# A change to a kernel

A Trainium2 kernel in Tile. Each change is traced through the code before it is run; then its result is given, and at the end why.

## The inputs

From the reference program:

~~~python
D_MODEL = 1024
BATCH = 1
SEQ = 1024
DEPTH = 2
GRID_W = 64
CTX_LEN = 256
HEAD_DIM = 64
A_Q_HEADS = 8
A_KV_HEADS = 2
A_GROUP = A_Q_HEADS // A_KV_HEADS
A_WINDOW = 128
A_BLOCK = 128
B_HEADS = 4
NA_ROWS = 8
NA_COLS = 16
C_CHANNELS = 256
C_CONV_WIDTH = 31
A_Q_W = A_Q_HEADS * HEAD_DIM
A_KV_W = A_KV_HEADS * HEAD_DIM
B_W = B_HEADS * HEAD_DIM
MIX_WIDTH = A_Q_W + B_W + C_CHANNELS
IN_WIDTH = A_Q_W + 2 * A_KV_W + 3 * B_W + 2 * C_CHANNELS
OFF_AQ = 0
OFF_AK = OFF_AQ + A_Q_W
OFF_AV = OFF_AK + A_KV_W
OFF_BQ = OFF_AV + A_KV_W
OFF_BK = OFF_BQ + B_W
OFF_BV = OFF_BK + B_W
OFF_C = OFF_BV + B_W
N_EXPERTS = 16
EXPERT_FF = 1024
EC_CAPACITY = 2
ROPE_BASE = 10000.0
LN_EPS = 1e-6
N_MOD = 6
MOD_INIT = 0.5
DEEPNORM_ALPHA = (2 * DEPTH) ** 0.25
DEEPNORM_BETA = (8 * DEPTH) ** -0.25
NEG_INF = -1e30
kernel_name = 'hybrid_diffusion_parallel_heads_ec_moe'
_drawn_inputs = setup_inputs
def setup_inputs(seed: int = 0) -> dict:
    key = jax.random.key(seed)
    ks = jax.random.split(key, 22)
    L, D = DEPTH, D_MODEL
    def nrm(k, shape, s):
        return s * jax.random.normal(k, shape, jnp.float32)
    return {
        'x': nrm(ks[0], (BATCH, SEQ, D), 1.0),
        'c': nrm(ks[1], (BATCH, D), 1.0),
        'ctx': nrm(ks[2], (BATCH, CTX_LEN, D), 1.0),
        'c_ctx': nrm(ks[3], (D,), 1.0),
        'w_mod': nrm(ks[4], (L, D, N_MOD * D), MOD_INIT * D ** -0.5),
        'b_mod': nrm(ks[5], (L, N_MOD * D), 0.02),
        'w_in': nrm(ks[6], (L, D, IN_WIDTH), D ** -0.5),
        'a_sink': nrm(ks[7], (L, A_Q_HEADS), 0.5),
        'nat_bias': nrm(ks[8], (L, B_HEADS, 2 * NA_ROWS - 1, 2 * NA_COLS - 1), 0.1),
        'conv_w': nrm(ks[9], (L, C_CONV_WIDTH, C_CHANNELS), C_CONV_WIDTH ** -0.5),
        'conv_b': nrm(ks[10], (L, C_CHANNELS), 0.02),
        'conv_ln_g': 1.0 + nrm(ks[11], (L, C_CHANNELS), 0.05),
        'conv_ln_b': nrm(ks[12], (L, C_CHANNELS), 0.02),
        'w_out': nrm(ks[13], (L, MIX_WIDTH, D), DEEPNORM_BETA * MIX_WIDTH ** -0.5),
        'ln1_g': 1.0 + nrm(ks[14], (L, D), 0.05),
        'ln1_b': nrm(ks[15], (L, D), 0.02),
        'w_router': nrm(ks[16], (L, D, N_EXPERTS), D ** -0.5),
        'w_gate': nrm(ks[17], (L, N_EXPERTS, D, EXPERT_FF), D ** -0.5),
        'w_up': nrm(ks[18], (L, N_EXPERTS, D, EXPERT_FF), D ** -0.5),
        'w_down': nrm(ks[19], (L, N_EXPERTS, EXPERT_FF, D), DEEPNORM_BETA * EXPERT_FF ** -0.5),
        'ln2_g': 1.0 + nrm(ks[20], (L, D), 0.05),
        'ln2_b': nrm(ks[21], (L, D), 0.02),
    }
def setup_inputs(seed=0):
    import zlib
    import numpy as np
    out = dict(_drawn_inputs(seed))
    spreads = {}
    factors = {'ctx': 200.0,
     'b_mod': 8.0,
     'a_sink': 200.0,
     'nat_bias': 64.0,
     'conv_b': 8.0,
     'conv_ln_g': 8.0,
     'conv_ln_b': 50.034,
     'c_ctx': 3.841}
    for name, (base, spread) in spreads.items():
        noise = np.random.default_rng([zlib.crc32(name.encode()), seed]).standard_normal(out[name].shape)
        drawn = base * np.exp(spread * noise) if base else spread * noise
        out[name] = jnp.asarray(drawn.astype(out[name].dtype))
    for name, factor in factors.items():
        out[name] = (out[name] * factor).astype(out[name].dtype)
    return out
~~~

## The kernel

This version passes the check below. Parts that the changes do not touch are left out, as marked.

~~~python
import math
import numpy as np
import concourse.bass as bass
import concourse.tile as tile
from concourse import mybir
F32 = mybir.dt.float32
F32R = mybir.dt.float32r
BF16 = mybir.dt.bfloat16
I32 = mybir.dt.int32
U32 = mybir.dt.uint32
AF = mybir.ActivationFunctionType
ALU = mybir.AluOpType
# ... lines 13 to 27 left out
def _nat_index():
    rows, cols, kr_n, kc_n = 16, 64, 8, 16
# ... lines 30 to 122 left out
class Plan:
    LAG = 0.1
    SLACK = 0.0
    def __init__(self, slack=0.0, lags=None, ported=False, **slots):
        self.ported = ported
        self.SLACK, self.lags = slack, lags or {}
        self.ops, self.slots = [], slots
    def new(self, name):
        return dict(name=name, users=[])
    def op(self, eng, cost, f, after=(), new=(), use=(), lag=None, rank=0.0, port=False):
        port = self.ported and (port or eng == "pool" and lag is None and cost > 0)
        o = dict(eng=eng, port=port, cost=cost, f=f, after=[x for x in after if x], new=list(new),
                 lag=self.lags.get(eng, self.LAG) if lag is None else lag, own=lag is None or lag <= self.LAG,
                 rank=rank, n=len(self.ops), end=None)
        for h in (*new, *use):
            h["users"].append(o)
        self.ops.append(o)
        return o
# ... lines 141 to 179 left out
class Kern:
# ... lines 181 to 184 left out
    def pool(self, name, bufs=1, psum=False, side="left"):
# ... lines 186 to 204 left out
    def split(self, hi, lo, src, hi_eng="act"):
# ... lines 206 to 210 left out
        nc.vector.tensor_tensor(lo, src, hi.bitcast(F32), op=ALU.subtract)
    def bcast_rows(self, src, n, parts=128):
# ... lines 213 to 263 left out
        ps = self.pool("adp", 1, psum=True)
# ... lines 265 to 328 left out
    def nrm(self, p, mv, n, tag):
        rs, nm = self.rstd(p, mv, n, tag)
# ... lines 331 to 338 left out
        nc.scalar.activation(x, x, AF.Identity, scale=rs, bias=nm)
        nc.gpsimd.tensor_tensor(x, x, g, op=ALU.mult)
    def p1(self, l, p, ps, vhi, vlo, W, prep_load, prep_split):
        nc = self.nc
        last = l == L - 1
        ve, ac, po, pe, sy = "dve", "act", "pool", "pe", "sync"
        eng = {ve: nc.vector, po: nc.gpsimd}
        P = Plan(slack=self.SL[l], x1=9, tp=2, pj=4, hf=3)
        load = lambda cost, f, **k: P.op(sy, cost, f, lag=2.2, **k)
        self.cnt["x1"] = self.cnt["pj"] = -1
        tiles = [8, 9] + list(range(8))
# ... lines 350 to 358 left out
        ld = []
        c, g = (1.46, 2.2) if l == 0 else (0.05, 0.0)
        mods = [P.op("mod", self.AD, lambda: None)] if l == 0 else []
        def values():
# ... lines 363 to 365 left out
            for i in range(3):
                fs = slice(i * 128, i * 128 + 128)
# ... lines 368 to 384 left out
        for n, t in enumerate(tiles):
# ... lines 386 to 390 left out
            def ld_x(q=q, ctx=ctx, row0=row0):
                q["x"] = self.rot(p, [128, D], F32, "x1", 9)
                src = (self.d["ctx"] if ctx else self.d["x"]) if l == 0 else self.s_accc if ctx else self.s_acc[l - 1]
# ... lines 394 to 403 left out
            def stats(dep, q=q, u=u):
# ... lines 405 to 408 left out
                def aggr():
                    mv = q["mv"] = self.rot(p, [128, 1, 2], F32, "mv", 10)
                    r = self.rot(p, [128, 2, 4], F32, "p1nr", 10)
                    q["rs"], q["nm"] = r[:, 0, :1], r[:, 1, :1]
# ... lines 413 to 416 left out
                def nm():
                    nc.vector.scalar_tensor_tensor(q["nm"], q["mv"][:, :, 0], -1.0, q["rs"], op0=ALU.mult, op1=ALU.mult)
# ... lines 419 to 424 left out
                return o, lambda: P.op(ve, 0.1, nm, [o], **u)
            def norm(e, dep, ns=slice(0, D), q=q, u=u):
                def f():
                    x = q["x"][:, ns]
                    if e == ve:
                        nc.vector.tensor_scalar(x, x, q["rs"], q["nm"], op0=ALU.mult, op1=ALU.add)
                    else:
                        nc.scalar.activation(x, x, AF.Identity, scale=q["rs"], bias=q["nm"])
                w = (ns.stop - ns.start) / D
                return P.op(e, (0.7 if e == ve else 1.05) * w + 0.06, f, dep, **u)
            if l > 0:
                o, nm = stats(o)
# ... lines 437 to 451 left out
                elif kind == "h":
                    z, o = nm(), []
# ... lines 454 to 458 left out
                else:
                    z = norm(ac, [nm()])
# ... lines 461 to 463 left out
                if not ctx:
                    def st_x(q=q, row0=row0):
                        nc.sync.dma_start(self.s_x[row0:row0 + 128], q["x"])
                    z = P.op(sy, 1.46, st_x, o, lag=2.2, **u)
# ... lines 468 to 472 left out
            z, nm = stats(o)
            e = ve if self.NORM[l][n] == "d" else ac
            q["n"] = norm(e, [nm(), *kept])
# ... lines 476 to 479 left out
        for gn, g in enumerate(groups):
# ... lines 481 to 483 left out
            for k in range(KC):
# ... lines 485 to 490 left out
                def mod(k=k, w=w, z=z, cond=cond):
                    z["h"] = self.rot(p, [128, 512], F32, "hf", 3)
                    nc.scalar.activation(z["h"][:, :w], z["t"][:, :w], AF.Identity, scale=self.modc[l][:, cond, 8 + k:9 + k],
# ... lines 494 to 509 left out
        for n, t in enumerate(tiles):
            hp, z, o = P.new("pj"), {}, None
            for h in range(2):
                def mm(t=t, z=z, h=h):
# ... lines 514 to 520 left out
                o = P.op(pe, 1.98, mm, [*made[t][h * 4:h * 4 + 4], *split, o], new=[] if h else [hp], use=[hp] if h else [],
# ... lines 522 to 525 left out
            P.op(ac, 0.4, put, [o], use=[hp], rank=-self.RK[l] * n)
# ... lines 527 to 529 left out
        for j in range(2):
            wl = load(1.46, lambda j=j: prep_load(j), after=[wl], rank=gr)
            ws = wl = P.op(ac, 2.2, lambda j=j: prep_split(j), [wl, made[0][0]], rank=gr)
            hp, z, o = P.new("pj"), {}, None
            for h in range(4):
                def mm(j=j, z=z, h=h):
# ... lines 536 to 542 left out
                o = P.op(pe, 1.29, mm, [*made[0], *made[1], *made[2], *made[3], ws, o], new=[] if h else [hp],
                         use=[hp] if h else [], rank=gr)
# ... lines 545 to 547 left out
            o = P.op(ac, 0.6, ev, [o], use=[hp], rank=gr)
            F["o", j] = o
        def gate():
            nc.vector.tensor_tensor(F[1], F[1], F[0], op=ALU.mult)
        o = P.op(ve, 0.62, gate, [F["o", 0], F["o", 1]], rank=gr)
# ... lines 553 to 570 left out
    def p2(self, l):
        nc = self.nc
        last = l == L - 1
# ... lines 574 to 576 left out
        hp = self.pool("h", 1)
        self.hhi = hp.tile([128, KC, NT], F32R, name="hhi")
        self.hlo = hp.tile([128, KC, NT], F32R, name="hlo")
        ps = self.pool("ps2", 1, psum=True)
# ... lines 581 to 616 left out
        ad = list(range(16, 48 - 2 * self.NAD)) if l == 0 else []
        chunks = []
        for gi, (kind, j, ct) in enumerate(todo):
# ... lines 620 to 625 left out
        def mms(c, fs):
# ... lines 627 to 629 left out
            m = -(-KC // (len(fs) + 1))
            for k in range(KC):
# ... lines 632 to 634 left out
                if fs and (k + 1) % m == 0:
                    fs.pop(0)()
            while fs:
                fs.pop(0)()
        def ev1(c):
# ... lines 640 to 650 left out
            nc.scalar.activation(f[:, :w], o[:, :w], AF.Copy, scale=0.125 if kind in ("q", "qb") else 1.0)
# ... lines 652 to 682 left out
        cols = columns()
# ... lines 684 to 687 left out
        for i in range(n + 2):
# ... lines 689 to 701 left out
            next(cols, None)
            if i % 4 == 0:
                next(cols, None)
# ... lines 705 to 717 left out
            for _ in range(0 if i >= n - 2 else 3 if i >= e0 and c["c0"] < NL else 1 if i >= e0 or c["c0"] < NL else 2):
                if taps and i >= wait:
# ... lines 720 to 722 left out
                    if f[2] is None:
# ... lines 724 to 728 left out
    NQ = 3
    ASL = 0.05, 0.0
    LAGS = dict(act=0.25, dve=0.15, pe=0.1, pool=0.1), dict(act=0.23, dve=0.22, pe=0.12, pool=0.12)
    UR = 0.0
    PS_, PST, PP = 3, 3, 4
# ... lines 734 to 740 stand in the diff
    DI = 0.65
# ... lines 742 to 748 stand in the diff
        nc = self.nc
        p = self.ep = self.pool("ea", 1, side="right")
        self.sp0 = self.pool("sp0", 1, psum=True, side="right")
        m = self.amask = p.tile([128, 384], BF16, name="amask")
        nc.gpsimd.memset(m, 0.0)
        for cm, base in ((-1, 0), (1, 256)):
            nc.gpsimd.affine_select(m, m, pattern=[[-cm, 384]], compare_op=ALU.is_ge, fill=NEG, base=base,
# ... lines 756 to 766 left out
    def early_units(self, l):
        self.units = self.make_units(l)
        items = []
        for i in range(2):
# ... lines 771 to 773 left out
            items.append(lambda u=u: [f() for f in (u["top"], *[g for _, _, g in u["rows"]])])
        return items
    def keys(self, p, name, n, src):
# ... lines 777 to 780 left out
        def load(g0=0, g1=n):
            for g in range(g0, g1):
                s = src(g)
# ... lines 784 to 788 left out
    def att_consts(self, l):
# ... lines 790 to 792 left out
        for i, cm in enumerate((1, -1)):
            m = p.tile([128, 128], BF16, name=f"bm{i}")
            nc.gpsimd.memset(m, 0.0)
            nc.gpsimd.affine_select(m, m, pattern=[[-cm, 128]], compare_op=ALU.is_ge, fill=NEG, base=0,
                                    channel_multiplier=cm)
            self.bm.append(m)
    def su_load(self, u, srcs, part):
# ... lines 800 to 802 left out
        t = u[x] = self.one(self.ep if i % self.NQ < 2 else self.ap_, [65 if part else 128, 1024], F32R,
                            f"{x}{i % self.NQ}")
# ... lines 805 to 816 left out
    def spsum(self):
        i = self.cnt["S"] = self.cnt.get("S", -1) + 1
        n = 2 if self.aps is None else 3
        p = self.sp0 if i % n < 2 else self.aps
        return p.tile([128, 512], F32, name=f"S{i % n}")
    def su_rows(self, u, sink, dst):
# ... lines 823 to 827 left out
        def neg():
            st["nm"] = p.tile([8, 128], F32R, name="nm", bufs=2)
            nc.scalar.activation(st["nm"], st["t"][:8, :128], AF.Copy, scale=-1.0)
        def put():
            nc.sync.dma_start(u["z"][64:65, :].bitcast(F32).rearrange("p (h q) -> p h q", h=8), st["nm"].bitcast(F32))
        def exp():
            st["e"] = p.tile([8, 128], F32, name="ex", bufs=2)
            nc.scalar.activation(st["e"], st["nm"].bitcast(F32), AF.Exp, bias=self.sinkc[:, sink:sink + 1])
        ops = [("pe", 0.11, turn), ("act", 0.16, neg), ("sync", 0.7, put)]
        if sink is not None:
            ops += [("act", 0.29, exp), ("sync", 0.7, lambda: nc.sync.dma_start(dst, st["e"]))]
        return ops
    def max_items(self, u, k, win, sink):
        nc = self.nc
        qs = lambda x: u["q"][:, x * 128:x * 128 + 128]
        def ctx2(s):
            st = {}
            def mm():
                st["o"] = self.spsum()
                for x in range(2):
                    nc.tensor.matmul(st["o"][:, x * 256:x * 256 + 256], qs(s + x), k(s + x)[:, NL:NT], start=True, stop=True)
            def red():
# ... lines 850 to 856 stand in the diff
        def ctx1(s):
            st = {}
            def mm():
                o = st["o"] = self.spsum()
                k0 = win(s)[0]
                nc.tensor.matmul(o[:, 0:256], qs(s), k(s)[:, NL:NT], start=True, stop=True)
                nc.tensor.matmul(o[:, 256:512], qs(s), k(s)[:, k0:k0 + 256], start=True, stop=True)
            def red():
                if s == 0:
                    alloc()
                nc.vector.reduce_max(u["m"][:, s:s + 1], st["o"][:, 0:256], axis=AX.X)
            def tab():
# ... lines 869 to 875 stand in the diff
                st["o"] = self.spsum()
                k0 = win(s)[0] + t0
                nc.tensor.matmul(st["o"][:, :w], qs(s), k(s)[:, k0:k0 + w], start=True, stop=True)
            def tab():
# ... lines 880 to 886 stand in the diff
                nc.vector.tensor_tensor(u["m"], r, self.sinkr[:, sink], op=ALU.max)
                r = u["m"]
            u["r"] = r
        u["top"] = top
        items = []
# ... lines 892 to 902 left out
    def unit(self, name, srcs, k, win, sink, tiles, pre=None, width=None, dst=None):
        u = {"tiles": tiles, "name": name, "win": width, "sink": sink, "loads": (2 * len(srcs), len(srcs))}
# ... lines 905 to 909 left out
        u["max"] = self.max_items(u, k, win, sink)
        u["rows"] = self.su_rows(u, sink, dst)
        return u
    def make_units(self, l):
        last = l == L - 1
# ... lines 915 to 938 left out
        for h in range(4):
# ... lines 940 to 945 left out
            def pre1(h=h, tb=tb):
                tb["t"] = self.rot(self.ap_, [128, TT_W], F32, "natt", 2)
                self.nc.sync.dma_start(tb["t"], self.d["natt"][l, h])
# ... lines 949 to 955 left out
            for u in range(2):
# ... lines 957 to 960 left out
                for t, (r0, r1) in enumerate(self.QR):
                    a, b = max(r0, u * 8), min(r1, u * 8 + 8)
                    if a < b:
                        j = (a - 2 * t + 6) * 64 if t < 4 else (12 + a - 2 * t + 3) * 64
                        tiles.append(dict(k=("b", h), v=2 + h, kt=t, c0=a * 64, w=(b - a) * 64, mask=None,
                                          first=False, o0=a * 64 - b0, tab=(tb, j), last=None))
                tiles[-1]["last"] = (512, self.s_o[u][4 + h // 2, r], self.s_denb[h:h + 1, b0:b0 + 512])
# ... lines 968 to 984 left out
        srcs, tiles = [], []
# ... lines 986 to 992 left out
            tiles[-1]["last"] = (256, self.s_o[2][4 + h // 2, r], self.s_denc[row:row + 1, :])
# ... lines 994 to 996 left out
    def t_score(self, u, t):
# ... lines 998 to 1001 left out
        o = self.rot(self.aps, [128, 512], F32, "ST", 3)
# ... lines 1003 to 1005 left out
        nc.tensor.matmul(o[:, :w], k2[:, sl], u["z"][:, c0:c0 + w], start=False, stop=mask is None)
        if mask is not None:
# ... lines 1008 to 1011 left out
    def t_add(self, u, t):
        w = t["w"]
        tb, j = t["tab"]
        x = self.rot(self.ap_, [128, 512], F32, "xb", 2)
        self.nc.vector.tensor_tensor(x[:, :w], t["ps"][:, :w], tb["t"][:, j:j + w], op=ALU.add)
        t["ps"] = x
    def t_exp(self, u, t):
        nc, w = self.nc, t["w"]
        t["P"] = self.rot(self.ap_, [128, 512], F32, "P", 4)
        nc.scalar.activation(t["P"][:, :w], t["ps"][:, :w], AF.Exp)
    def t_pv(self, u, t):
        nc, w, o0 = self.nc, t["w"], t["o0"]
        if t["first"]:
            u["o"] = self.rot(self.aps, [128, 512], F32, "O", 2)
        o = t["o"] = u["o"]
        nc.tensor.matmul(o[:V1, o0:o0 + w], self.v[:, t["kt"], t["v"] * V1:t["v"] * V1 + V1], t["P"][:, :w],
                         start=t["first"], stop=t["last"] is not None)
    def t_out(self, u, t):
        w = t["last"][0]
        t["os"] = self.rot(self.ap_, [128, 512], F32, "os", self.OS)
        self.nc.scalar.activation(t["os"][:V1, :w], t["o"][:V1, :w], AF.Copy)
    def t_put(self, t, eng):
        w, odst, ddst = t["last"]
        a, b = t["os"][0:64, :w], t["os"][64:65, :w]
# ... lines 1036 to 1039 left out
    def recip(self, src, outs, w, sink=None):
        nc = self.nc
        st = {}
        def load():
            for i, a in enumerate([src] + ([] if sink is None else [sink])):
                t = st[i] = self.rot(self.cp, [128, 32], F32, "rcp", 4)
                nc.sync.dma_start(t[:, :w], a)
        def out():
            t = st[0][:, :w]
            if sink is not None:
# ... lines 1050 to 1054 left out
    def conv_taps(self, l):
        nc, p = self.nc, self.cvp
        last = l == L - 1
# ... lines 1058 to 1073 left out
        def tap(st, un, ct, w, t):
# ... lines 1075 to 1080 left out
            if t == 0:
                nc.scalar.activation(y, h, AF.Identity, scale=c, bias=self.cpar[:, 0, ct:ct + 1])
            else:
                z = st["z", t] = self.rot(p, [128, 512], F32, "csq", 2)
                nc.scalar.activation(z[:, :w], h, AF.Copy, scale=c)
        def acc(st, un, ct, w, t):
            if t:
                nc.gpsimd.tensor_tensor(st["y"], st["y"], st.pop(("z", t))[:, :w], op=ALU.add)
        for un, (c0, s0, sn) in enumerate([(0, 0, NL), (512, 0, NL)] + ([] if last else [(NL, NL, NC_)])):
# ... lines 1090 to 1092 left out
            ld = [lambda ct=ct, st=st[ct], a=(un, ct, c0, w, s0, sn): load(st, *a) for ct in range(2)]
            tp = [[[lambda f=f, ct=ct, t=t, st=st[ct], a=(un, ct, w): f(st, *a, t) for f in (tap, acc)]
                   for t in range(31)] for ct in range(2)]
            lst = []
            for ct in range(2):
                lst.append((un, ct, None, [ld[ct]]))
# ... lines 1099 to 1101 left out
    def conv_ln(self, P, l, un, after):
        nc, p = self.nc, self.ap_
        un, c0, w, acc = self.cun[un]
        cp, n = self.cpar, w // 128
        ve, ac, po, pe, sy = "dve", "act", "pool", "pe", "sync"
        st = {}
        fp = 4 * w / 2400
        ps = [P.new("S") for _ in range(2)]
        def mean():
            st["mu"] = self.spsum()
            for ct in range(2):
                nc.tensor.matmul(st["mu"][:, :w], self.onesc, acc[ct], start=ct == 0, stop=ct == 1)
        def sub(ct):
            nc.vector.tensor_tensor(acc[ct], acc[ct], st["mu"][:, :w], op=ALU.subtract)
        def sq(ct):
            q = st["q", ct] = self.rot(self.cvp, [128, 512], F32, "csq", 2)
            nc.scalar.activation(q[:, :w], acc[ct], AF.Square)
# ... lines 1119 to 1138 left out
        def scale(y):
            nc.vector.tensor_tensor(y, y, st["rb"][:, :w], op=ALU.mult)
        def gate(ct):
            st["g", ct] = self.rot(self.cvp, [128, 512], F32, "csq", 2)[:, :w]
            nc.scalar.activation(st["g", ct], acc[ct], AF.Tanh)
        def silu(ct):
            nc.vector.scalar_tensor_tensor(acc[ct], st["g", ct], 1.0, acc[ct], op0=ALU.add, op1=ALU.mult)
        def shift(y, ct):
            nc.vector.tensor_scalar(y, y, cp[:, 1, ct:ct + 1], cp[:, 2, ct:ct + 1], op0=ALU.mult, op1=ALU.add)
        k = self.NR[l]
        mu = P.op(pe, 2 * fp, mean, after, new=[ps[0]], rank=k)
# ... lines 1150 to 1157 stand in the diff
        o = P.op(sy, 0.65, get, [o], lag=2.2, rank=k)
# ... lines 1159 to 1169 stand in the diff
        last = l == L - 1
        self.rawp = self.pool("raw", 1)
        self.ap_ = self.pool("att", 1)
        self.aps = self.pool("attp", 1, psum=True)
        cm = self.tc.manual_schedule()
# ... lines 1175 to 1189 left out
        self.place(p, [128, 512], F32, "P0", "P1", "P2", "P3", "xb0", "xb1", *[f"os{i}" for i in range(self.OS)])
# ... lines 1191 to 1194 left out
        def ad_load(i):
            adw[i] = self.rot(self.rawp, [128, 2, D], F32, "raw", 4)
            self.adaln_load(adw[i], l, 48 - 2 * self.NAD + 2 * i)
        def ad_red(i, f):
            f(adw[i], self.one(self.ap_, [128, D], BF16, "adk"))
        nm = 48 if last else 96
        mod = {}
        def mod_turn():
            mod["t"] = self.spsum()
            nc.tensor.transpose(mod["t"][:nm, :128], self.modc[l].rearrange("p a b -> p (a b)")[:, :nm], self.ident)
        def mod_copy():
            mod["r"] = self.one(self.ap_, [96, 128], F32, "mt")
            nc.scalar.activation(mod["r"][:nm], mod["t"][:nm, :128], AF.Copy)
        def mod_put():
            nc.sync.dma_start(self.s_mod[l, :nm], mod["r"][:nm])
        self.wraw = []
        def w_out():
            raw = self.rot(self.rawp, [128, 2, D], F32, "raw", 4)
            nc.sync.dma_start(raw, self.d["wout"][l, len(self.wraw)])
# ... lines 1214 to 1223 stand in the diff
        firsts, sunk = [], {}
        nu = len(units)
        pv = exp = None
        for k, u in enumerate(units):
            base = -self.UR * k
            H = {x: P.new(x) for x in ("q", "z", "m")}
            kind, name = u["name"]
            ld = []
            for part in range(2):
                x = "qz"[part]
                if k < 3:
                    held.append(P.op("none", 0.0, lambda: None, held[-1:], new=[H[x]], rank=1000.0))
                    ld.append(P.op("in", self.Q2 + part, lambda: None, held[-1:]) if k == 2 else held[-1])
                else:
                    extra = [P.new("nats")] if u["win"] and kind == "B" and part == 0 else []
                    H["nats"] = H.get("nats", []) + extra
                    c = max(u["loads"][part] * self.DI, (1.46, 0.73)[part]) + (2.1 if extra else 0.0)
                    ld.append(P.op(sy, c, lambda u=u, part=part: u["load"](part),
                                   new=[H[x], *extra], lag=2.2, rank=base + self.MX[l]))
            need = [kb[name]] if kind == "B" else kb[1:] if (kind, name) == ("C", 2) else []
            rows = [ld[1]]
            if k >= 2:
                prev = None
                at = units[k - 2]["at"]
                lead = len(at) - self.LG[l]
                for n, (s, item) in enumerate((s, x) for s in range(8) for x in u["max"][s]):
                    c, f, reds = item
                    gate = at[min(len(at) - 1, max(0, int(self.LG[l] + s * lead * self.PC[l] / 8)))]
                    h = P.new("S")
                    o = P.op(pe, c, f, [ld[0], *need, gate], new=[h], use=[H["q"]], rank=base + self.MX[l])
# ... lines 1254 to 1260 stand in the diff
                        dict(new=[hx], use=[hn]), dict(use=[hx], lag=2.2)]
                made = []
                for n, ((e, c, f), kw) in enumerate(zip(u["rows"], uses)):
                    dep = [o, None, ld[1], made[1] if n == 3 else None, None][n], made[n - 1] if n in (1, 2, 4) else None
                    made.append(P.op(e, c, f, dep, rank=base + self.MX[l], **kw))
                rows, sunk[name] = made[2:3], made[4:5]
            if "pre1" in u:
                H["natt"] = P.new("natt")
                tab = P.op(sy, 2.2, u["pre1"], [firsts[k - 2]], new=[H["natt"]], lag=2.2, rank=base)
            firsts.append(None)
            u["at"] = []
            for n, t in enumerate(u["tiles"]):
                w = t["w"]
                hs, hp = P.new("ST"), P.new("P")
                c = 2 * cost(w) + (0.213 if t["mask"] is not None else 0.0)
                o = P.op(pe, c, lambda u=u, t=t: self.t_score(u, t), [*ld, *rows, *need, ops[-1] if ops else None],
                         new=[hs], use=[H["q"], H["z"]], rank=base)
                ops.append(o)
                u["at"].append(o)
                firsts[k] = firsts[k] or o
# ... lines 1281 to 1298 stand in the diff
                             [o], use=[h], lag=2.2, rank=base)
                    done.setdefault(u["name"], []).append(o)
        raws = []
        if last:
            cols = []
        else:
            cols = []
            for i in range(self.NAD):
                h = P.new("raw")
# ... lines 1308 to 1314 stand in the diff
        P.op(sy, 0.65, mod_put, [o], lag=2.2)
        for c in range(4):
            n = self.WO0[l] + (0 if last else 12 * self.NAD) + self.WO[l] * c
            P.op(sy, 2.92, w_out, [ops[min(n, len(ops) - 1)]], new=[P.new("raw")])
        lane = {}
        for un, lst in enumerate(self.taps):
            w = self.cun[un][2]
            ends = []
            for ct in range(2):
                ld = acc = x = None
                i = ct if un else 0
                for _, c, t, fs in lst:
                    if c != ct:
                        continue
# ... lines 1329 to 1338 stand in the diff
            self.conv_ln(P, l, un, ends)
        self.late = []
        def rec(names, parts, fs):
            if units[-1]["name"] in names:
                self.late.append((parts, *fs))
# ... lines 1344 to 1350 stand in the diff
            rec([("A", 4 * h + i) for i in range(4)], (h,), self.recip(
                f(self.s_dena[h]), [(g * 64, g * 64 + 64, f(self.s_r[h][g * 6:g * 6 + 4])) for g in range(2)], 32,
                f(self.s_sinka[h])))
        for i in range(4):
            row = (i % 2) * 6 + 4 + i // 2
            f = lambda a: a.rearrange("(p c) -> p c", c=8)
# ... lines 1357 to 1374 left out
    def p4(self, l):
        nc, d = self.nc, self.d
        last = l == L - 1
# ... lines 1378 to 1380 left out
        ps = self.pool("p4p", 1, psum=True, side="right")
# ... lines 1382 to 1399 left out
        tiles = [(t, 0) for t in range(8)] + ([] if last else [(8, 1), (9, 1)])
# ... lines 1401 to 1403 left out
        ve, ac, po, pe, sy = "dve", "act", "pool", "pe", "sync"
        P = Plan(ported=True, ot=3, rb=3, x=2, oh=3, t1=4, po=3, hT=1, lg=2, ac=1, raw=4, w=4)
        eng = {ve: nc.vector, po: nc.gpsimd}
        tt = {ve: 1.16, po: 2.32}
        load = lambda cost, f, **k: P.op(sy, cost, f, lag=2.2, **k)
# ... lines 1409 to 1412 left out
        for c in range(4):
# ... lines 1414 to 1423 left out
            o = P.op(ac if c >= self.WD else ve, 1.8 if c >= self.WD else 1.13, hi, new=[hw[c]], use=[hr[c]], rank=self.WR[l] - self.WS[l] * c,
                     port=c < self.WD)
            W.append(P.op(ve, 2.28, lo, [o], use=[hr[c]], rank=self.WR[l] - self.WS[l] * c, port=True))
# ... lines 1427 to 1429 left out
        for parts, f, g in self.late:
            o = P.op(ve, 0.3, g, [load(0.3, f, rank=-60.0 * min(parts))], lag=2.5, port=True)
# ... lines 1432 to 1451 left out
        for i, (t, cond) in enumerate(tiles):
# ... lines 1453 to 1460 left out
            src = self.s_o[part][:, :, cs].rearrange("c p q -> p c q")
            gain, scale, shift = range(3)
            old = -self.ORD[l] * i
            H = {k: P.new(k) for k in ("ot", "rb", "x", "oh", "t1", "hT", "ac")}
            def ld_o(q=q, src=src, i=i):
                q["ot"] = self.rot(p, [128, KC, 128], F32, "ot", 3)
                k = 6 if i < 2 else KC
                nc.sync.dma_start(q["ot"][:, :k], src[:, :k])
            def ld_c(q=q, src=src):
                nc.sync.dma_start(q["ot"][:, 6:], src[:, 6:])
# ... lines 1471 to 1479 left out
            a = load(1.2, ld_o, new=[H["ot"]], rank=old)
            c = load(0.4, ld_c, use=[H["ot"]], after=[a], rank=old - 20.0) if i < 2 else a
            b = load(1.2, ld_r, new=[H["rb"]], after=late[part], rank=old)
            x = load(1.46, ld_x, new=[H["x"]], rank=old + (self.XE if i == 1 else 0.0))
            def den(q=q, i=i):
                (nc.vector if i < 2 else nc.gpsimd).tensor_tensor(q["ot"][:, 0:6], q["ot"][:, 0:6], q["rb"], op=ALU.mult)
            a = P.op(ve if i < 2 else po, 0.96 if i < 2 else 1.77, den, [a, b], use=[H["ot"], H["rb"]], rank=old, port=True)
            halves = [(0, 2), (2, 4), (4, 6), (6, 8)] if i < 2 else [(0, 8)]
            parts = []
            for k0, k1 in halves:
# ... lines 1490 to 1500 left out
                o = P.op(ve if i < self.HD[l] else ac, 0.1 + (0.5 if i < self.HD[l] else 0.85) * w, hi, [a, c] if k1 == 8 else [a], new=[H["oh"]] if k0 == 0 else [],
                         use=[H["ot"]] + ([H["oh"]] if k0 else []), rank=old, port=i < self.HD[l])
                o = P.op(el, tt[el] * w + 0.05, lo, [o], use=[H["ot"], H["oh"]], rank=old, port=True)
                parts += [o] * ((k1 - k0) // 2)
            gated, first = [], None
            hp = P.new("po")
            for n in range(2):
                o = None
                for k in range(4):
                    def mm(q=q, n=n, k=k):
# ... lines 1511 to 1518 left out
                    o = P.op(pe, 1.395, mm, [parts[k], W[k], o or first], new=[hp] if n == 0 and k == 0 else [],
                             use=[H["oh"], hw[k]] + ([hp] if n or k else []), rank=old)
                    first = first or o
                def gate(q=q, n=n, cond=cond):
                    nc.vector.tensor_tensor(q["o"][:, n], q["o"][:, n], rows[cond][0][:, n * 512:n * 512 + 512], op=ALU.mult)
                gated.append(P.op(ve, 0.7, gate, [o, lrow[cond][0], *gated[-1:]], use=[hp, hrow[cond][0]],
# ... lines 1525 to 1529 left out
            def stats(dep, q=q):
# ... lines 1531 to 1534 left out
                def aggr():
                    mv = q["mv"] = self.rot(p, [128, 1, 2], F32, "mv4", 6)
                    r = self.rot(p, [128, 2, 4], F32, "p4nr", 8)
                    q["rs"], q["nm"] = r[:, 0, :1], r[:, 1, :1]
# ... lines 1539 to 1542 left out
                u = dict(use=[hp], rank=old)
# ... lines 1544 to 1548 left out
            def sums(dep, src, hold, made, q=q):
                def sum1():
                    s5 = q["s5"] = self.rot(p, [128, 5], F32, "s5", 4)
                    nc.scalar.activation(self.one(p, [128, D], BF16, "jk4"), src(), AF.Copy, accum_out=s5[:, 0:1])
                def mean():
                    nc.scalar.activation(q["s5"][:, 1:2], q["s5"][:, 0:1], AF.Copy, scale=-1.0 / D / (made or 1.0))
                def sq():
                    nc.scalar.activation(self.one(p, [128, D], BF16, "jk4"), src(), AF.Square, bias=q["s5"][:, 1:2],
                                         accum_out=q["s5"][:, 2:3])
# ... lines 1558 to 1565 left out
                o = P.op(ac, 1.3, sq, [o], **u)
                return P.op(po, 1.5, root, [o], **u)
            def affine(dep, src, g, b, uses, q=q):
                def norm():
                    if src is not None:
                        q["t1"] = self.rot(p, [128, D], F32, "t1", 4)
                    nc.scalar.activation(q["t1"], q["t1"] if src is None else src(), AF.Identity, scale=q["s5"][:, 3:4],
# ... lines 1573 to 1575 left out
                o = P.op(ac, 1.25, norm, dep, new=[] if src is None else [H["t1"]],
                         use=[H["t1"]] if src is None else [hp], rank=old)
                u = dict(use=[H["t1"], *uses], rank=old)
                o = P.op(po, 2.36, lambda: rows_of(g, ALU.mult), [o], **u)
                return P.op(po, 2.36, lambda: rows_of(b, ALU.add), [o], **u)
            def affine_o(dep, g, b, uses, new=None, q=q):
# ... lines 1582 to 1591 left out
                u = dict(use=[hp] + uses, rank=old)
                o = P.op(ve, 1.28, f1, dep, **u)
                if new is None:
# ... lines 1595 to 1597 left out
                o1 = P.op(ve, 0.72, lambda: f3(0), [o], new=[new], lag=wait, **u)
                return [o1, P.op(ve, 0.72, lambda: f3(1), [o], use=u["use"] + [new], rank=old - 0.5, lag=wait)]
            o = []
            for n in range(2):
# ... lines 1602 to 1605 left out
                o.append(P.op(ve, 0.7, total, [gated[n], x], use=[H["x"], hp], rank=old))
            def grown(n, q=q):
# ... lines 1608 to 1610 left out
                nc.scalar.activation(q["ac"][:, ns], q["o"][:, n], AF.Copy, scale=ALPHA)
            def grown_a(q=q):
                q["ac"] = self.rot(p, [128, D], F32, "ac", 1)
                q["s5"] = self.rot(p, [128, 5], F32, "s5", 4)
                nc.scalar.activation(q["ac"], q["t1"], AF.Copy, scale=ALPHA, accum_out=q["s5"][:, 0:1])
# ... lines 1616 to 1618 left out
            if side:
                o = sums(o, lambda q=q: wide(q), hp, None)
                o = affine([o, *ln], lambda q=q: wide(q), lambda: lng, lambda: lnb, [])
                y = [P.op(ac, 1.27, grown_a, [o], new=[H["ac"]], use=[H["t1"]], rank=old)]
                o = sums(y, lambda q=q: q["t1"], H["t1"], ALPHA)
                o = affine([o, *lrow[cond][1:]], None, g, b, hrow[cond][1:])
                o = [o, o]
            else:
# ... lines 1627 to 1629 left out
                y = [P.op(ac, 0.6, lambda n=n, f=grown: f(n), [y[n]], new=[] if n else [H["ac"]],
                          use=[hp] + ([H["ac"]] if n else []), rank=old) for n in range(2)]
                o = affine_o([o, *y, *lrow[cond][1:]], g, b, hrow[cond][1:], H["t1"])
            P.op(sy, 1.46, put, y, use=[H["ac"]], lag=2.2, rank=old)
# ... lines 1634 to 1636 left out
            P.op(sy, 1.46, put2, o, use=[H["t1"]], lag=2.2, rank=old)
            c = []
            for h in range(2):
# ... lines 1640 to 1647 left out
                z = P.op(pe, 0.44, tr, [o[h]], use=[H["t1"], hp], rank=old)
                c.append(P.op(ac, 0.49, cp, [z, *c[-1:]], new=[H["hT"]] if h == 0 else [],
                              use=[hp] + ([H["hT"]] if h else []), rank=old))
# ... lines 1651 to 1655 left out
            def top(q=q):
                sm = q["sm"] = p.tile([128, 4], F32, name="sm", bufs=2)
                nc.vector.tensor_reduce(sm[:, 0:1], q["lg"][:, :NE], axis=AX.X, op=ALU.max, negate=True)
            def ex(q=q):
# ... lines 1660 to 1663 left out
            def share(q=q):
                nc.scalar.activation(q["e"], q["e"], AF.Copy, scale=q["sm"][:, 2:3])
            o = P.op(pe, self.CG if ctx else 1.75, logits, [*c, lw], new=[hl], use=[H["hT"]], rank=old)
            o = P.op(ve, 0.1, top, [o], use=[hl], rank=old)
            o = P.op(ac, 0.3, ex, [o], use=[hl], rank=old)
            o = P.op(ac, 0.25, share, [P.op(ve, 0.15, rel, [o], rank=old)], rank=old,
                     lag=2.0 if i < 7 else None)
# ... lines 1671 to 1673 left out
                nc.tensor.transpose(q["at"][:NE, :128], q["e"], self.ident)
# ... lines 1675 to 1680 left out
        P.LAG = Plan.LAG
        rounds, merge, (few, pick) = self.topk(rp, ps, aff, not last)
        self.S = {}
# ... lines 1684 to 1740 left out
    WD = 1
# ... lines 1742 to 1748 left out
    def topk(self, p, ps, aff, ctx):
# ... lines 1750 to 1754 left out
        def rounds(k, m, a):
            fs = []
# ... lines 1757 to 1815 left out
    def moe(self, l, out):
        nc, d = self.nc, self.d
        last = l == L - 1
        p = self.mp if last else self.pool("moe", 1)
        ps = self.pool("moep", 1, psum=True)
# ... lines 1821 to 1825 left out
        S = self.S
# ... lines 1827 to 1849 left out
        def xprep(e, h):
            x, xc = S["x", e]
            if h == 0:
                S["xt", e] = p.tile([128, KC, 2, nt], F32R, name="xt", bufs=1)
                w, cs, src = 128, slice(lat0, nt), x
            else:
                w, cs, src = 32, slice(0, 32), xc
# ... lines 1857 to 1871 left out
        def mm_gu0(e, c):
# ... lines 1873 to 1876 left out
            for f in range(2):
                for k in range(KC):
                    fs = slice(f * 128, f * 128 + 128)
# ... lines 1880 to 2097 left out
    def close_last(self, l, out, E, g, mm_d, yo, S, p, ps):
        nc = self.nc
        e = NE - 1
        ve, ac, po, pe, sy = "dve", "act", "pool", "pe", "sync"
        eng = {ve: nc.vector, po: nc.gpsimd}
        P = Plan(gu=8)
# ... lines 2104 to 2113 left out
        at, o = {}, P.op("in", self.X0, lambda: None)
# ... lines 2115 to 2118 left out
        for h in range(2):
# ... lines 2120 to 2131 left out
            for t in range(8):
                z, hp = {}, P.new("gu")
                def mm(t=t, z=z, hi=hi, lo=lo):
# ... lines 2135 to 2142 left out
        for t in range(8):
# ... lines 2144 to 2147 left out
            def sq(t=t):
                j = self.cnt["jk"] = self.cnt["jk"] + 1
                nc.scalar.activation(E["junk"][:, j % 2], x[t], AF.Square, bias=col(1, t), accum_out=col(2, t))
# ... lines 2151 to 2154 left out
            def nm(t=t):
# ... lines 2156 to 2216 left out
~~~

## The check

Each version is built for the chip and then run in the instruction-level simulator with its race detector on. The run must end, and the outputs must be finite and agree with the reference within bounds. A version can fail by a data race, a semaphore race, a deadlock, NaN or inf, wrong values, a read of memory that it has not written, or a refusal by the build. The simulator fills memory that was never written with NaN and refuses most reads of bytes that still belong to an earlier tile. Tile gives a tile its slot at its first write; tiles of one tag take their slots in the order in which the code first writes them, while other ready work may be reordered; a deadlock over slots is found when the kernel is built. The race detector takes semaphore waits and drains, with what follows from them, as order. Queue order serves between TensorE's matmuls and transposes, except in the row-tile case below; on another engine it does not order a compute instruction's write after an earlier compute instruction's read, whatever the distance. It also counts as data races, when nothing orders them, two engines on one PSUM bank and 32-partition quadrant, reads included; two matmuls from different row tiles of one tiling mode into one bank and quadrant; and two Pool instructions in which different Q7 cores both read or both write the same 16 partitions, the cores being counted from each operand's start partition. A wait on an engine's compute instruction covers its earlier compute instructions. Most reads of SBUF or PSUM bytes last written under another tensor's name are refused, padding included.

## Change 1, to the kernel above

~~~diff
--- before.py
+++ after.py
@@ -734,7 +734,7 @@
     MX = 0.0, 0.0
     LG, PC = (1, 1), (1.0, 1.0)
     GS = 1, 1
-    AP0, AP1, AR = 10, 10, 0.0
+    AP0, AP1, AR = 10, 24, 0.0
     WO0 = 8, 8
     CR = 10.0, 40.0
     NR = 300.0, 100.0
@@ -742,7 +742,7 @@
     OS, GE2 = 3, ("pool", "pool")
     Q2, SB = 7.0, (11.0, 13.0)
     MR = 300.0, 300.0
-    NAD = 8
+    NAD = 5
     WO = 16, 16
     NWRAW = 1
     def early(self, l):
@@ -850,7 +850,7 @@
                 if s == 0:
                     alloc()
                 nc.vector.reduce_max(u["m"][:, s:s + 2], st["o"].rearrange("p (a b) -> p a b", a=2), axis=AX.X)
-            return 0.23, mm, [(0.6, red)]
+            return 0.25, mm, [(0.69, red)]
         def alloc():
             u["m"] = self.ep.tile([128, 8], F32, name="m", bufs=3)
             u["m2"] = self.ep.tile([128, 8], F32, name="m2", bufs=3)
@@ -869,7 +869,7 @@
                 j = self.ep.tile([128, 384], BF16, name="jk")
                 m = u["m"][:, s:s + 1]
                 nc.vector.tensor_tensor_reduce(j[:, :256], st["o"][:, 256:512], win(s)[2][:, 0:256], 1.0, m, ALU.add, ALU.max, m)
-            return 0.23, mm, [(0.33, red), (0.4, tab)]
+            return 0.25, mm, [(0.42, red), (0.57, tab)]
         def window(s, w, t0):
             st = {}
             def mm():
@@ -880,7 +880,7 @@
                 j = self.ep.tile([128, 384], BF16, name="jk")
                 nc.vector.tensor_tensor_reduce(j[:, :w], st["o"][:, :w], win(s)[2][:, t0:t0 + w], 1.0, u["m"][:, s:s + 1],
                                                ALU.add, ALU.max, u["m2"][:, s:s + 1])
-            return max(0.11, w / 2400), mm, [(0.13 + w / 960, tab)]
+            return max(0.11, 0.02 + w / 2400), mm, [(0.29 + w / 960, tab)]
         def top():
             r = u["m2"] if win else u["m"]
             if sink is not None:
@@ -1150,8 +1150,8 @@
         o = None
         for ct in range(2):
             q = P.new("csq")
-            o1 = P.op(ve, 0.07 + w / 960, lambda ct=ct: sub(ct), [mu], use=[ps[0]], rank=k)
-            o1 = P.op(ac, 0.1 + w / 1200, lambda ct=ct: sq(ct), [o1], new=[q], rank=k)
+            o1 = P.op(ve, 0.15 + w / 960, lambda ct=ct: sub(ct), [mu], use=[ps[0]], rank=k)
+            o1 = P.op(ac, 0.2 + w / 1200, lambda ct=ct: sq(ct), [o1], new=[q], rank=k)
             o = P.op(pe, fp, lambda ct=ct: var(ct), [o1, o], new=[ps[1]] if ct == 0 else [], use=[q] + ([ps[1]] if ct else []), rank=k)
         o = P.op(ac, 0.05 + w / 1200, keep, [o], use=[ps[1]], rank=k)
         o = P.op(sy, 0.65, put, [o], lag=2.2, rank=k)
@@ -1159,11 +1159,11 @@
         o = P.op(po, 2.1, root, [o], lag=2.2, rank=k)
         o = P.op(sy, 0.7, row, [o], lag=2.2, rank=k)
         for ct in range(2):
-            x = P.op(ve, 0.07 + w / 960, lambda ct=ct: scale(acc[ct]), [o], rank=k)
-            x = P.op(ve, 0.13 + w / 960, lambda ct=ct: shift(acc[ct], ct), [x], rank=k)
+            x = P.op(ve, 0.15 + w / 960, lambda ct=ct: scale(acc[ct]), [o], rank=k, port=True)
+            x = P.op(ve, 0.15 + w / 1300, lambda ct=ct: shift(acc[ct], ct), [x], rank=k, port=True)
             h = P.new("csq")
-            x = P.op(ac, 0.1 + w / 1200, lambda ct=ct: gate(ct), [x], new=[h], rank=k)
-            x = P.op(ve, 0.07 + w / 960, lambda ct=ct: silu(ct), [x], use=[h], rank=k)
+            x = P.op(ac, 0.2 + w / 1200, lambda ct=ct: gate(ct), [x], new=[h], rank=k)
+            x = P.op(ve, 0.15 + w / 960, lambda ct=ct: silu(ct), [x], use=[h], rank=k, port=True)
             P.op(sy, 0.73, lambda ct=ct: nc.sync.dma_start(self.s_o[un][6 + ct], acc[ct]), [x], lag=2.2, rank=k)
     def attention(self, l):
         nc = self.nc
@@ -1214,10 +1214,10 @@
             self.wraw.append(raw)
         units = self.units
         ve, ac, po, pe, sy = "dve", "act", "pool", "pe", "sync"
-        P = Plan(slack=self.ASL[l], lags=self.LAGS[l], S=self.PS_, ST=self.PST, O=2, P=self.PP, xb=2, os=self.OS, q=self.NQ, z=self.NQ, m=3, nm=2, ex=2, csq=2,
+        P = Plan(slack=self.ASL[l], lags=self.LAGS[l], ported=True, S=self.PS_, ST=self.PST, O=2, P=self.PP, xb=2, os=self.OS, q=self.NQ, z=self.NQ, m=3, nm=2, ex=2, csq=2,
                  raw=4, natt=2, nats=1, rcp=2)
         held = []
-        cost = lambda w: max(0.11, w / 2400)
+        cost = lambda w: max(0.11, 0.02 + w / 2400)
         ops, done = [], {}
         kb = [P.op(sy, 2.7, lambda h=h: kbload(h, h + 1), lag=2.2) if h else P.op(sy, self.SB[l], lambda: None, rank=1000.0, lag=2.2)
               for h in range(4)]
@@ -1254,7 +1254,7 @@
                     for m, (c, g) in enumerate(reds):
                         prev = o = P.op(ve, c, g, [o, prev], new=[H["m"]] if prev is None else [],
                                         use=[h, *H.get("nats", [])] + ([H["m"]] if prev else []), rank=base + self.MX[l])
-                o = P.op(ve, 0.08, u["top"], [prev], use=[H["m"]], rank=base + self.MX[l]) if u["sink"] is not None else \
+                o = P.op(ve, 0.15, u["top"], [prev], use=[H["m"]], rank=base + self.MX[l], port=True) if u["sink"] is not None else \
                     P.op("none", 0.0, u["top"], [prev])
                 h, hn, hx = P.new("S"), P.new("nm"), P.new("ex")
                 uses = [dict(new=[h], use=[H["m"]]), dict(new=[hn], use=[h]), dict(use=[hn, H["z"]], lag=2.2),
@@ -1281,18 +1281,18 @@
                 src = hs
                 if "tab" in t:
                     src = P.new("xb")
-                    o = P.op(ve, 0.07 + w / 960, lambda u=u, t=t: self.t_add(u, t), [o, tab], new=[src], use=[hs, H["natt"]], rank=base)
-                exp = o = P.op(ac, 0.07 + w / 1190, lambda u=u, t=t: self.t_exp(u, t), [o, exp], new=[hp], use=[src], rank=base)
+                    o = P.op(ve, 0.15 + w / 960, lambda u=u, t=t: self.t_add(u, t), [o, tab], new=[src], use=[hs, H["natt"]], rank=base)
+                exp = o = P.op(ac, 0.17 + w / 1190, lambda u=u, t=t: self.t_exp(u, t), [o, exp], new=[hp], use=[src], rank=base)
                 if t["first"]:
                     ho = P.new("O")
                 fin = t["last"] is not None
-                c = 4 * w / 2400
+                c = 0.05 + 4 * w / 2400
                 pv = o = P.op(pe, c, lambda u=u, t=t: self.t_pv(u, t), [o, pv], new=[ho] if t["first"] else [],
                               use=[hp, H["z"]] + ([] if t["first"] else [ho]), rank=base)
                 if fin:
                     w = t["last"][0]
                     h = P.new("os")
-                    o = P.op(ac, 0.05 + w / 1200, lambda u=u, t=t: self.t_out(u, t), [o], new=[h], use=[ho], rank=base)
+                    o = P.op(ac, 0.16 + w / 1200, lambda u=u, t=t: self.t_out(u, t), [o], new=[h], use=[ho], rank=base)
                     g = k >= nu - self.GS[l]
                     g = self.GE2[l] if g else sy
                     o = P.op(g, {po: 2.04, sy: 1.1, ac: 0.13}[g], lambda u=u, t=t, g=g: self.t_put(t, {po: nc.gpsimd, sy: nc.sync, ac: nc.scalar}[g]),
@@ -1308,7 +1308,7 @@
                 raws.append(h)
                 o = P.op(sy, 2.92, lambda i=i: ad_load(i), [ops[min(self.AP0 + self.AP1 * i, len(ops) - 1)]], new=[h], lag=2.2)
                 for j, f in enumerate(self.adaln_items(l, 48 - 2 * self.NAD + 2 * i)):
-                    cols.append(P.op(ve, 1.2, lambda i=i, f=f: ad_red(i, f), [o], use=[h], rank=self.AR))
+                    cols.append(P.op(ve, 1.36, lambda i=i, f=f: ad_red(i, f), [o], use=[h], rank=self.AR, port=True))
         h = P.new("S")
         o = P.op(pe, 0.11, mod_turn, cols, new=[h], rank=self.MR[l])
         o = P.op(ac, 0.16, mod_copy, [o], use=[h])
@@ -1329,10 +1329,10 @@
                     if t is None:
                         ld = P.op(po if un else sy, 1.14 if un else 0.8, fs[0], [lane.get(i)], lag=2.2, rank=self.CR[l])
                     elif t == 0:
-                        x = acc = P.op(ac, 0.2 + w / 1250, fs[0], [ld], rank=self.CR[l])
+                        x = acc = P.op(ac, 0.29 + w / 1200, fs[0], [ld], rank=self.CR[l])
                     else:
                         h = P.new("csq")
-                        x = P.op(ac, 0.2 + w / 1250, fs[0], [x, ld], new=[h], rank=self.CR[l])
+                        x = P.op(ac, 0.29 + w / 1200, fs[0], [x, ld], new=[h], rank=self.CR[l])
                         acc = P.op(po, 0.15 + w / 480, fs[1], [x, acc], use=[h], rank=self.CR[l])
                 lane[i] = x or lane.get(i)
                 ends.append(acc)
@@ -1344,7 +1344,7 @@
                 return
             h = P.new("rcp")
             o = P.op(sy, 1.3, fs[0], [x for n in names for x in done[n] + sunk.get(n, [])], new=[h], lag=2.2)
-            P.op(ve, 0.35, fs[1], [o], use=[h], lag=2.2)
+            P.op(ve, 0.5, fs[1], [o], use=[h], lag=2.2, port=True)
             P.op(sy, 1.3, lambda: None, [P.ops[-1]])
         for h in range(2):
             f = lambda a: a.rearrange("a b -> (a b)").rearrange("(p c) -> p c", c=32)
~~~

### Trace

1. The diff, hunk by hunk.
- `AP1` 10 to 24: the score index that gates each `ad_load`, hence the order of tag `raw`.
- `NAD` 8 to 5: the number of `ad_load` calls, their column indices, the range `ad` in `p2`, and the gate of `w_out`.
- `ctx2`, `ctx1`, `window`: returned costs only; no operand changes.
- `conv_ln`: costs, and `port=True` on three DVE operations; tags `csq` and `S` keep their handles.
- `attention`: `ported=True` in the Plan, and the `cost` lambda.
- `u["top"]`: cost and port.
- `t_add`, `t_exp`, `t_pv`, `t_out`: costs.
- `ad_red`: cost and port.
- Conv taps: ACT costs.
- `rcp`: cost and port.

2. Do the adaLN columns still cover the whole range? `ad = list(range(16, 48 - 2 * self.NAD))` ran over 16..31 and now runs over 16..37, which is 22 columns instead of 16. In attention, `self.adaln_load(adw[i], l, 48 - 2 * self.NAD + 2 * i)` starts at 38 and, with i = 0, 2, 4, gives 38, 42, 46. With two columns per load the last covers 46 and 47. There is neither gap nor overlap. The `p2` loop that spends the extra six columns, through `cols = columns()` and `next(cols, None)`, has its bounds in left-out lines, so nothing is concluded there.

3. Do the cost changes alter data? `Plan.op` stores `cost`, and stores `port = self.ported and (...)`. Neither reaches an instruction; they steer only the order in which callbacks are emitted. The scheduler body is left out. Dependences through `after`, `new` and `use` stay as written, so the PSUM handles `S`, `ST` and `O` keep the same users. Pool operations with `lag is None`, such as the conv `acc` add, now also carry the port flag. That models the DVE and GpSimd sharing of SBUF ports, which the Trainium skill's SBUF page describes as blocking rather than a correctness rule. Nothing fails from these edits alone.

4. New operand legality: no instruction gains or changes an operand. Shapes stay `[128, 2, D]` for `raw`, `[128, 512]` for `P` and `xb`, and `[128, 32]` for `rcp`. The tile sizes do not grow, so space is unchanged in the printed lines.

5. In attention, tag `raw` has two kinds of user. The first is `adw[i] = self.rot(self.rawp, [128, 2, D], F32, "raw", 4)`, released by its `ad_red` operations. The second is `raw = self.rot(self.rawp, [128, 2, D], F32, "raw", 4)` in `w_out`, followed by `self.wraw.append(raw)`. Four `w_out` calls fill four tiles with W_out for `p4`, whose W operations use `hr[c]` for c in 0..3. The consumers' bodies are left out, but no attention operation in print reads `self.wraw`. The four W tiles therefore occupy all four slots until they are read later. Can an `ad_load` now come after a `w_out`?

6. Gates before the change, layer 0. The `ad_load` gates are `ops[10 + 10*i]`, i = 0..7: 10, 20, ..., 80. The `w_out` gates are `n = 8 + 12*8 + 16*c`: 104, 120, 136, 152. All eight adaLN loads are gated before the first W load. Allocations 0..7 go to adaLN and 8..11 to W, so W gets slots 0, 1, 2, 3, once each.

7. Gates after the change, layer 0. The `ad_load` gates are `10 + 24*i`: 10, 34, 58, 82, 106. The `w_out` gates are `8 + 60 + 16*c`: 68, 84, 100, 116. The gate order is ad0 (10), ad1 (34), ad2 (58), w0 (68), ad3 (82), w1 (84), w2 (100), ad4 (106), w3 (116). The two families interleave.

8. Could the clamp `min(..., len(ops) - 1)` hide this? The eight A units have 76 score tiles in all. Four B heads add two units each with context and row tiles, and twelve C heads add 16 tiles in all. The total is well above 116, so the gates stay distinct. Scores are chained by `ops[-1] if ops else None`, so `ops[68]` precedes `ops[106]` by 38 score tiles of at least a few tenths of a microsecond each.

9. Could the Plan hold w0 back until ad4 is issued? The call is `P.op(sy, 2.92, w_out, [ops[min(n, len(ops) - 1)]], new=[P.new("raw")])`, with rank 0.0 like the `ad_load` operations. It has no `after` on any `ad_load`. When gate 68 opens, at most ad0, ad1 and ad2 hold a slot, so one of `raw=4` is free. The W handle's only user is the load itself, since no other operation names it. The Plan is thus given nothing that keeps the slot reserved for `p4`. Its selection rule is in left-out lines, but no printed dependence prevents the interleaving.

10. Slots with the order of step 7, rotating over 4: ad0 slot 0, ad1 slot 1, ad2 slot 2, w0 slot 3, ad3 slot 0, w1 slot 1, w2 slot 2, ad4 slot 3, w3 slot 0. The fifth adaLN load takes slot 3, where W_out chunk 0 waits for `p4`. The body of `rot` is left out; its count argument 4 and the `placed` names of the kind `P0`..`P3` show cyclic slots. Any one `ad_load` issued after a `w_out` is already too many: nine allocations must leave four live W tiles in four slots, so the last four allocations have to be the W tiles.

11. How does it show? The first write of the ad4 tile needs the slot of w0, which is released only after its last accessor, the split in `p4`. That split is emitted after attention. Meanwhile `cols.append(P.op(ve, 1.36, ... ad_red(i, f), [o], use=[h], ...))` waits on ad4, `mod_turn` waits on `cols`, and `mod_copy` waits on `mod_turn` on ScalarE. `p4` work on ScalarE and VectorE likely waits for attention work that stands behind those in their queues, and SP stands at the ad4 load. The load waits for the `p4` read, and the `p4` read waits behind work that needs the load: a cycle over a slot, found at build. If the tile were instead dropped on reuse, `p4` would read another tile's bytes; Tile's release after all accessors favours the cycle.

12. Remaining place: layer 1 has `cols = []` and no `ad_load`, with W gates 8, 24, 40, 56. W takes the four slots alone, so that layer is sound.

13. Weighing. The column ranges close, and the cost and port edits only reorder. The combined change of `AP1` and `NAD` makes gate 106 for adaLN fall after gates 68, 84 and 100 for W_out, so a slot needed until `p4` is asked for during attention. The expected first failure is a deadlock over the `raw` slots when the kernel is built. The unseen scheduler and `rot` bodies leave some room for a different order.

Verdict before the run: it deadlocks (chance of passing: 17 in 100).

### Result

The version deadlocked.

~~~text
DeadlockException: Deadlock detected!
Tile raw3_4641 (needed by I-4642, InstDMACopy from kernel.py::308) is waiting for a slot of tag 'raw3' (without tag= or offset=, a tile's tag is its name) of pool 'raw' (bufs=1); all of that tag's slots are held by raw3_3852.
If the tiles on a line above must be live at the same time, raise bufs= for their tag or give some of them another tag.
  line 2214, in kernel: nc = _build(arrays)
  line 2208, in _build: with tile.TileContext(nc) as tc:
~~~

## Trying a fix

Steps 7, 10 and 11 found it. The message's tag `raw3` is slot 3, held by `raw3_3852`, likely step 10's first W_out chunk; `raw3_4641`, likely the fifth adaLN tile, needs it for its load I-4642. The W loads must follow the adaLN reductions in the Plan, whatever the gates.

~~~diff
--- before.py
+++ after.py
@@ -1316,5 +1316,5 @@
         for c in range(4):
             n = self.WO0[l] + (0 if last else 12 * self.NAD) + self.WO[l] * c
-            P.op(sy, 2.92, w_out, [ops[min(n, len(ops) - 1)]], new=[P.new("raw")])
+            P.op(sy, 2.92, w_out, [ops[min(n, len(ops) - 1)], *cols], new=[P.new("raw")])
         lane = {}
         for un, lst in enumerate(self.taps):
~~~

Each W load now follows every `ad_red`, so all five adaLN tiles are allocated and reduced first; the four W tiles then take slots 1, 2, 3 and 0. In the last layer `cols` is empty and nothing changes. The added edges make no cycle, since the reductions depend only on their loads. The risks are the left-out `p2` loop, which must spend 22 columns, and another order fault under the ported Plan. Both seem less likely than a pass. Chance of passing: 79 in 100.

The patched version passed the check.

The run confirms that four W tiles fit once the adaLN work is ordered first; the patched version was not run on a chip. The patch cures the fault and keeps the whole change, but adds more order than needed. "must follow the adaLN reductions" is too strong: the slots ask that the W tiles come after the last `ad_load`, and that each W tile wait for the reductions of the tile that had its slot before it. What the patch gives up is the overlap of W loads with pending reductions. That `raw3` is slot 3 rests on the left-out `rot`.

## Why change 1 failed

One slot has one live tile: that rule decides the case, and it comes from the message and the code. The Plan could not protect the kept tiles, because the handle of a W load has no user but the load, while `self.wraw` keeps the tile. Before the change only the gates did: the last `ad_load` stood at 80 and the first `w_out` at 104.

On a chip. The build stops while the instructions are being ordered, so no program exists and nothing reaches a chip.

The trace in hindsight. Steps 6, 7 and 10 decided it, with the gate orders and the slot rotation. Step 8's counts are only partly printed, since most of `make_units` is left out. Its "twelve C heads" would fit `A_Q_HEADS = 8` plus `B_HEADS = 4`. Its "two units each" for the B heads is doubtful, since `c0=a * 64` beside `o0=a * 64 - b0` reads as two halves of one unit. The claim that the total exceeds 116 therefore rests partly on inference, though the deadlock agrees with the order found. Step 10 assumed the body of `rot`; the slot name in the message supports it. Steps 9 and 11 rested on the left-out selection rule and left-out `p4` lines; the result supports the interleaving and shows that the build finds the deadlock. Step 2 left open whether `p2` spends its six extra columns; the pass of the patched version, which keeps `NAD` at 5, speaks for it.

To carry over. When a change alters the gates or count of loads that share a rotating tag with tiles kept for a later phase, and the kept tiles fill all of its slots, recompute both gate lists and check that every short-lived load still precedes the first kept one, or state that order as a dependence.
